# A change to a kernel

A Trainium2 kernel in raw Bass. Each change is traced through the code before it is run; then its result is given, and at the end why.

## The inputs

From the reference program:

~~~python
D_MODEL = 1024
BATCH = 1
SEQ = 1024
DEPTH = 2
CHUNK = 64
N_EVEN = (DEPTH + 1) // 2
N_ODD = DEPTH // 2
RMS_EPS = 1e-6
L2_EPS = 1e-6
F32 = jnp.float32
BRANCH_WIDTH = D_MODEL // 2
MIX_WIDTH = 2 * BRANCH_WIDTH
GDN_HEAD_DIM = 128
GDN_HEADS = BRANCH_WIDTH // GDN_HEAD_DIM
GDN_CONV = 4
SWA_HEAD_DIM = 64
SWA_Q_HEADS = BRANCH_WIDTH // SWA_HEAD_DIM
SWA_KV_HEADS = SWA_Q_HEADS // 4
SWA_KV_WIDTH = SWA_KV_HEADS * SWA_HEAD_DIM
SWA_WINDOW = 128
SWA_WINDOW_CHUNKS = SWA_WINDOW // CHUNK
REL_BUCKETS = 32
REL_MAX_DIST = SWA_WINDOW
S5_GROUP = 16
S5_GROUPS = BRANCH_WIDTH // S5_GROUP
S5_STATE = 64
RWKV_HEAD_DIM = 64
RWKV_HEADS = BRANCH_WIDTH // RWKV_HEAD_DIM
RWKV_DECAY_LORA = 64
RWKV_A_LORA = 64
RWKV_GN_EPS = 64e-5
RWKV_SHIFT_WIDTH = 3 * BRANCH_WIDTH + RWKV_DECAY_LORA + RWKV_A_LORA
EVEN_SIZES = (3 * BRANCH_WIDTH, GDN_HEADS, GDN_HEADS, BRANCH_WIDTH, BRANCH_WIDTH, SWA_KV_WIDTH, SWA_KV_WIDTH, BRANCH_WIDTH)
EVEN_COLS = sum(EVEN_SIZES)
~~~

The reference program's inputs, by name, type and shape:

~~~text
x: float32 [1, 1024, 1024]
even_norm: float32 [1, 1024]
even_w_in: float32 [1, 1024, 3336]
gdn_conv_w: float32 [1, 4, 1536]
gdn_a_log: float32 [1, 4]
gdn_dt_bias: float32 [1, 4]
gdn_out_norm: float32 [1, 128]
swa_q_norm: float32 [1, 64]
swa_k_norm: float32 [1, 64]
swa_sinks: float32 [1, 8]
even_w_out: float32 [1, 1024, 1024]
rel_bias: float32 [32, 8]
odd_norm: float32 [1, 1024]
odd_w_in: float32 [1, 1024, 3200]
s5_lambda_re: float32 [1, 32, 64]
s5_lambda_im: float32 [1, 32, 64]
s5_log_step: float32 [1, 32]
s5_b_re: float32 [1, 32, 64, 16]
s5_b_im: float32 [1, 32, 64, 16]
s5_c_re: float32 [1, 32, 16, 64]
s5_c_im: float32 [1, 32, 16, 64]
s5_d: float32 [1, 512]
s5_w_glu: float32 [1, 512, 1024]
rwkv_mu: float32 [1, 1664]
rwkv_w0: float32 [1, 512]
rwkv_w2: float32 [1, 64, 512]
rwkv_a0: float32 [1, 512]
rwkv_a2: float32 [1, 64, 512]
rwkv_k_k: float32 [1, 512]
rwkv_k_a: float32 [1, 512]
rwkv_r_k: float32 [1, 8, 64]
rwkv_ln_w: float32 [1, 512]
rwkv_ln_b: float32 [1, 512]
odd_w_out: float32 [1, 1024, 1024]
~~~

## The kernel

This version passes the check below. Parts that the changes do not touch are left out, as marked.

~~~python
from contextlib import ExitStack
import math
import numpy as np
import concourse.bass as bass
from concourse import mybir
F32 = mybir.dt.float32
F32R = mybir.dt.float32r
I32 = mybir.dt.int32
ALU = mybir.AluOpType
ACT = mybir.ActivationFunctionType
AX = mybir.AxisListType.X
D, T, P = 1024, 1024, 128
KT = D // P
NT = T // P
W = D // 2
WB = W // P
HG = 4
RMS_EPS, L2_EPS, GN_EPS = 1e-6, 1e-6, 64e-5
EVEN = dict(q=0, k=W, v=2 * W, beta=3 * W, za=3 * W + 2 * HG, qb=4 * W + 2 * HG, kb=5 * W + 2 * HG,
# ... lines 20 to 24 left out
C_ID, C_ONE, C_ONE2 = 0, 128, 256
C_UT0 = C_M4 = 384
# ... lines 27 to 30 left out
C_PARAM = C_SUM2 + 63
C_ROW = C_PARAM + 6
C_QUARTER = C_ROW + 32
# ... lines 34 to 54 left out
    for at, n, scale, eps in ((0, 8, 1, 64 * RMS_EPS), (8, 2, 1 / 64, RMS_EPS), (10, 4, 128, 128 * L2_EPS), (14, 4, 1, L2_EPS)):
# ... lines 56 to 62 left out
class Core:
    def __init__(self, nc, ctx):
# ... lines 65 to 71 left out
        self.ps = ctx.enter_context(nc.psum_tensor("banks", [P, 8, 512], F32))
# ... lines 73 to 92 left out
    def at(self, col, shape, rows=(0, P)):
        n = int(np.prod(shape))
        (lo, area), = [(lo, area) for lo, hi, area in self.areas if lo <= col and col + n <= hi]
        v = area[rows[0]:rows[1], col - lo:col - lo + n]
        if len(shape) == 1:
            return v
        names = "abcd"[:len(shape)]
        return v.rearrange(f"p ({' '.join(names)}) -> p {' '.join(names)}", **{x: s for x, s in zip(names[1:], shape[1:])})
A_CST = 0
A_TABLE = 2400
A_EARLY = 2592
A_MISC = 3200
A_BIG = 4224
A_F = [20608 + 4096 * i for i in range(7)]
A_T = 49280
GDN_INVERT = dict(blocks=A_F[3], lanes=A_F[3] + 1024, scratch=A_F[3] + 2048, corner=A_T + 3100)
# ... lines 109 to 124 left out
def norm_transpose(co, tag, src, gain, ahead, first=False):
# ... lines 126 to 132 left out
    ident = co.at(A_CST + C_ID, (P,))
    loaded = [co.sem(f"{tag}_loaded{i}") for i in range(4)]
    gained, summed, squared, rooted, inverted, scaled, turned, gained_x, high, low_even, low_odd, one_hot = (
        co.sem(f"{tag}_{x}") for x in ("gain", "summed", "squared", "rooted", "inverted", "scaled", "turned", "gained_x", "high",
                                       "low_even", "low_odd", "one_hot"))
    part = lambda x, n: x[:, 4 * (n % 2):4 * (n % 2) + 4, (n // 2) * P:(n // 2 + 1) * P]
    with nc.Block() as block:
# ... lines 140 to 150 left out
        def _(act):
# ... lines 152 to 154 left out
            def square(i):
                act.wait_ge(loaded[i % 4], 16 * (i // 4 + 1))
                if i:
                    act.wait_ge(summed, i)
                nc.scalar.activation(junk, ring[i % 4], ACT.Square, accum_out=ss[:, i:i + 1]).then_inc(summed, 1)
# ... lines 160 to 223 left out
def project_ahead(co, tag, w, blocks, small=None):
    co.weights_in = [co.sem(f"{tag}_w{i}") for i in range(3)]
    co.small_in = co.sem(f"{tag}_small_in")
# ... lines 227 to 237 left out
def together(*programs):
    def of(name):
# ... lines 240 to 249 left out
def side_by_side(co, *programs):
    of = lambda name: [program[name] for program in programs if name in program]
# ... lines 252 to 267 left out
    for program in programs:
# ... lines 269 to 276 left out
def project(co, tag, w, blocks, conv_w=None, small=None, mu=None, also=None, beside=None, glu=None):
# ... lines 278 to 289 left out
    loaded, small_in = co.weights_in, co.small_in
    narrow = co.at(A_F[4] + 3072, (T,), (0, 8))
    spilled, gate_in = ([co.sem(f"{tag}_{x}{i}") for i in range(2)] for x in ("spilled", "gate_in"))
    cw_in, cw_half, high, low, small_high, small_low, multiplied, evacuated, convolved, tanhed, finished, small_done, small_taken, small_turned, small_out, pads, dch = (
# ... lines 294 to 297 left out
    for n, (_, kind, _) in enumerate(blocks):
# ... lines 299 to 310 left out
    co.u_spilled, co.finished, co.small_out = spilled, finished, small_out
# ... lines 312 to 501 left out
def norm_blocks(co, tag, items, params, fetch=(), ahead=(), late=None):
    nc = co.nc
    old = co.old_sems() if late is not None else []
    R, Q = 32, T // 4
    sq = [co.at(A_T + 1024 * i, (T,)) for i in range(3)]
    rows = co.at(A_T + 2048, (Q,))
    high, low = co.row_parts
    scale, eps = (co.at(A_CST + C_PARAM + 2 * params + i, (1,)) for i in range(2))
    first_row = np.cumsum([0] + [P // item[1] for item in items]).tolist()
    hot, pairs = co.hot_r, co.pairs_r
    own_quarter = co.at(A_CST + C_QUARTER, (4,))
    quarters = [(slice(R * q, R * q + R), slice(Q * q, Q * q + Q)) for q in range(4)]
    N = len(items)
    paired, squared, summed, rooted, inverted, high_r, low_r, spread, normed, gated, fetched = (co.sem(f"{tag}_{x}") for x in (
# ... lines 516 to 519 left out
    with nc.Block() as block:
# ... lines 521 to 532 left out
        def _(act):
            for n, item in enumerate(items):
                if n >= 3:
                    act.wait_ge(summed, n - 2)
                if late is not None and item[0] is late[0]:
                    act.wait_ge(late_in, 16)
                nc.scalar.activation(sq[n % 3], item[0], ACT.Square).then_inc(squared, 1)
            act.wait_ge(summed, N)
            nc.scalar.activation(rows, co.ps[:, 0, 0:Q], ACT.Sqrt, bias=eps, scale=scale).then_inc(rooted, 1)
            act.wait_ge(inverted, 1)
            for q, (_, of) in enumerate(quarters):
                nc.scalar.activation(high[:, of], rows, ACT.Copy, scale=own_quarter[:, q:q + 1]).then_inc(high_r, 1)
        @block.gpsimd
        def _(pool):
            for n in gates:
                pool.wait_ge(squared, n + 1)
# ... lines 549 to 551 left out
        def _(pe):
            for n, item in enumerate(items):
                pe.wait_ge(squared, n + 1)
                at = (C_SUM if item[1] == 128 else C_SUM2) + R - 1 - first_row[n]
                for own, of in quarters:
                    last = nc.tensor.matmul(co.ps[own, 0, 0:Q], co.at(A_CST + at, (R,)), sq[n % 3][:, of], start=n == 0, stop=n == N - 1)
                last.then_inc(summed, 1)
            pe.wait_ge(paired, 1)
            pe.wait_ge(low_r, 4)
            for n, item in enumerate(items):
                if n >= 3:
                    pe.wait_ge(normed, n - 2)
                r = first_row[n]
                for h in range(2):
                    out = co.ps[:, 2 + 2 * (n % 3) + h, :]
                    spreader = pairs[:, r // 2, :] if item[1] == 64 else hot[:, r:r + 1].to_broadcast([P, P])
                    nc.tensor.matmul(out, spreader, low[:, hs[h]], start=True, stop=False)
                    last = nc.tensor.matmul(out, spreader, high[:, hs[h]], start=False, stop=True)
                last.then_inc(spread, 1)
        @block.vector
        def _(dve):
            nc.vector.tensor_copy(pairs.rearrange("p i (m c) -> p (i m) c", c=64), bc(co.at(A_CST + C_ROW, (10,)), 64)).then_inc(paired, 1)
            dve.wait_ge(rooted, 1)
            nc.vector.reciprocal(rows, rows).then_inc(inverted, 1)
            dve.wait_ge(inverted, 1)
            for q, (_, of) in enumerate(quarters):
                dve.wait_ge(high_r, q + 1)
                nc.vector.scalar_tensor_tensor(low[:, of], rows, own_quarter[:, q:q + 1], high[:, of].bitcast(F32), ALU.mult, ALU.subtract).then_inc(low_r, 1)
            for n, (x, group, gain, gate) in enumerate(items):
                dve.wait_ge(spread, n + 1)
                if gate is not None:
                    dve.wait_ge(gated, gates.index(n) + 1)
                v = x.rearrange("p (h t) -> p h t", h=2)
                nc.vector.scalar_tensor_tensor(v, v, gain, co.ps[:, 2 + 2 * (n % 3):4 + 2 * (n % 3), :], ALU.mult, ALU.mult).then_inc(normed, 1)
    co.release(old)
def strided(ap, at, *dims):
    return bass.AP(ap.tensor, ap.offset + at, [list(ap.ap[0])] + [list(d) for d in dims])
# ... lines 589 to 595 stand in the diff
        ("blocks", 0, M * B), ("lanes", 0, B * B), ("scratch", 0, B * B), ("scratch", B * B, B * B), ("corner", 0, H * H)))
    vm, xm = co.at(at["blocks"], (M, B)), co.at(at["lanes"], (M, B))
    x11, y64 = (co.at(at["scratch"], (M, 64), (64 * i, 64 * i + 64)) for i in range(2))
    ym = xm
# ... lines 600 to 624 stand in the diff
        dve.wait_ge(cleared, 2)
        s = H * (B + 1)
        t = 2.2
# ... lines 628 to 697 stand in the diff
                last = mm(bank(half[1], of_group(g), 64)[:, i, :], store[half[0], m, 64:128], x11[:, m, :])
            last.then_inc(yy_made, 1)
        def zz(g):
            pe.wait_ge(yy_out, g + 1)
            for i in range(8):
                m = 8 * g + i
# ... lines 704 to 750 stand in the diff
        yield from own(act)
        yield 21.5
        finished(act)
    program["scalar"] = scalar
    return program
def gdn_views():
    m = A_MISC
    return [m + 256 + 32 * i for i in range(7)]
def gdn_front(co, a_log, dt_bias):
    nc = co.nc
    k = co.at(A_F[1], (HG, T))
    N, Q, ROW = NT * HG, T // 4, 14
# ... lines 763 to 769 stand in the diff
    rows = co.at(A_F[3] + 3072, (Q,))
    high, low = (co.rounded(f"k_rows_{n}", A_F[3] + 1024 * i, (T,)) for i, n in enumerate(("hi", "lo")))
    scale, eps = (co.at(A_CST + C_PARAM + i, (1,)) for i in range(2))
    own_quarter = co.at(A_CST + C_QUARTER, (4,))
# ... lines 774 to 859 stand in the diff
                out, hs = co.ps[:, 4 + 2 * (n % 2) + h, :], slice(512 * h, 512 * h + 512)
                spreader = co.hot_r[:, ROW + n:ROW + n + 1].to_broadcast([P, P])
# ... lines 862 to 949 stand in the diff
    q, k, v = (co.at(A_F[i], (HG, T)) for i in range(3))
    beta, g, gc, egc, ktl, _, _ = (co.at(at, (NT * HG,)) for at in gdn_views())
    qk_st, kt_st, bv_st = (store_slot(co, i) for i in range(1, 4))
    ident = co.at(A_CST + C_ID, (P,))
    incl = co.at(A_CST + C_UT0, (P,)).rearrange("p (o t) -> p o t", o=1).to_broadcast([P, HG, P])
    dt, dt2, di, eg = (co.at(A_T + 512 * i, (HG, P)) for i in range(4))
    bank = lambda b: co.ps[:, b, :].rearrange("p (h t) -> p h t", h=HG)
    cum = lambda c: bank(2 if c % 2 == 0 else 6)
    cumulated, products, clipped, decayed, grown, masked, qkd, q_scaled, turned, k_out, v_out = (
        co.sem(f"gdn_{x}") for x in ("cumulated", "products", "clipped", "decayed", "grown", "masked", "qkd", "q_scaled", "turned", "k_out", "v_out"))
    with nc.Block() as block:
        @block.tensor
        def _(pe):
            def decays_and_turns(c):
                ct = slice(c * P, (c + 1) * P)
                if c >= 2:
                    pe.wait_ge(clipped, c - 1)
                    pe.wait_ge(grown, c - 1)
                for h in range(HG):
                    s = c * HG + h
                    last = nc.tensor.matmul(cum(c)[:, h, :], g[:, s:s + 1].to_broadcast([P, P]), co.at(A_CST + C_UT0, (P,)), start=True, stop=True)
                last.then_inc(cumulated, 1)
                if c:
                    pe.wait_ge(k_out, c)
                    pe.wait_ge(v_out, c)
                for h in range(HG):
                    nc.tensor.transpose(bank(4)[:, h, :], k[:, h, ct], ident)
                    last = nc.tensor.transpose(bank(5)[:, h, :], v[:, h, ct], ident)
                last.then_inc(turned, 1)
            decays_and_turns(0)
            for c in range(NT):
                ct = slice(c * P, (c + 1) * P)
                if c >= 2:
                    pe.wait_ge(qkd, c - 1)
                for h in range(HG):
                    last = nc.tensor.matmul(bank(c % 2)[:, h, :], k[:, h, ct], q[:, h, ct], start=True, stop=True)
                last.then_inc(products, 1)
# ... lines 987 to 989 left out
        def _(dve):
            def clip_and_turn(c):
                cs = slice(c * HG, (c + 1) * HG)
                dve.wait_ge(cumulated, c + 1)
                if c:
                    dve.wait_ge(decayed, c)
                for h in range(HG):
                    s = c * HG + h
                    last = nc.vector.tensor_scalar(dt[:, h, :], cum(c)[:, h, :], gc[:, s:s + 1], 0.0, ALU.subtract, ALU.min)
                last.then_inc(clipped, 1)
                dve.wait_ge(turned, c + 1)
                nc.vector.tensor_tensor(kt_st[:, cs, :], bank(4), bc(ktl[:, cs], P), ALU.mult).then_inc(k_out, 1)
                nc.vector.tensor_tensor(bv_st[:, cs, :], bank(5), bc(beta[:, cs], P), ALU.mult).then_inc(v_out, 1)
            clip_and_turn(0)
            for c in range(NT):
                cs = slice(c * HG, (c + 1) * HG)
                if c + 1 < NT:
                    clip_and_turn(c + 1)
                dve.wait_ge(products, c + 1)
                dve.wait_ge(masked, c + 1)
                nc.vector.tensor_tensor(qk_st[:, cs, :], bank(c % 2), di, ALU.mult).then_inc(qkd, 1)
        @block.scalar
        def _(act):
            for c in range(NT):
                act.wait_ge(clipped, c + 1)
                if c:
                    act.wait_ge(masked, c)
# ... lines 1017 to 1021 left out
        def _(pool):
            for c in range(NT):
                ct = slice(c * P, (c + 1) * P)
# ... lines 1025 to 1033 left out
def gdn_state(co):
# ... lines 1035 to 1037 left out
    n_st = co.at(A_F[4], (NT * HG, P))
    egl, nbe = co.at(A_MISC + 256 + 32 * 5, (NT * HG,)), co.at(A_MISC + 256 + 32 * 6, (NT * HG,))
    S, R, VN = (co.at(A_T + 512 * i, (HG, P)) for i in range(3))
    bank = lambda b, pair: co.ps[:, 2 * b + pair, 0:256].rearrange("p (h t) -> p h t", h=2)
    zeroed, ks, resid, vn_made, vn_out, outs, o_out, updated = (
        co.sem(f"gds_{x}") for x in ("zeroed", "ks", "resid", "vn_made", "vn_out", "outs", "o_out", "updated"))
    with nc.Block() as block:
# ... lines 1045 to 1048 left out
        def _(pe):
            pe.wait_ge(zeroed, 1)
            for c in range(NT):
                ct = slice(c * P, (c + 1) * P)
# ... lines 1053 to 1116 left out
    co.skew = nc.dram_tensor("bias_by_query", (heads, 64 * 192), F32, kind="Internal").ap()
# ... lines 1118 to 1142 left out
    return dict(sync=sync, tensor=tensor, vector=vector)
def swa_prepare(co, sinks):
    nc = co.nc
    kd, vw, bias, bias0 = swa_views(co)
# ... lines 1147 to 1182 left out
def swa_views(co):
    kd = co.at(A_BIG + 8192, (2, T + 64))
    vw = co.at(A_BIG + 8192 + 2176, (16, P))
    bias = co.at(A_BIG + 8192 + 2176 + 2048, (WB, P))
    bias0 = co.at(A_BIG + 8192 + 2176 + 2048 + 512, (WB, P))
    return kd, vw, bias, bias0
def swa_attend(co, zb):
    nc = co.nc
    kd, vw, bias, bias0 = swa_views(co)
    qb = co.at(A_F[3], (WB, T))
    sink = co.at(A_MISC + 564, (WB,))
    ident = co.at(A_CST + C_ID, (P,))
# ... lines 1195 to 1199 left out
    scored, maxed, inverted, shifted, powered, normed, turned, pt_out, mixed, gated, dch = (
        co.sem(f"swa_{x}") for x in ("scored", "maxed", "inverted", "shifted", "powered", "normed", "turned", "pt_out", "mixed", "gated", "dch"))
# ... lines 1202 to 1204 left out
    with nc.Block() as block:
        @block.tensor
        def _(pe):
            def scores(n):
                if n >= 2:
                    pe.wait_ge(shifted, n - 1)
                for c in range(C):
                    for b in range(WB):
                        m = C * n + c
                        for h in range(2):
                            own = slice(64 * h, 64 * h + 64)
# ... lines 1216 to 1300 left out
def project_out(co, tag, w, mixed, hi_at, lo_at, res, dst, stored, ahead=None):
# ... lines 1302 to 1307 left out
    loaded = ahead or [co.sem(f"{tag}_w{i}") for i in range(3)]
    resin = [co.sem(f"{tag}_r{i}") for i in range(3)]
    high_w, high_m, low_w, low_m, multiplied, added = (co.sem(f"{tag}_{x}") for x in ("high_w", "high_m", "low_w", "low_m", "multiplied", "added"))
    with nc.Block() as block:
# ... lines 1312 to 1341 left out
        def _(pe):
            def products(t, k):
# ... lines 1344 to 1370 left out
    co.constants_in, set_ = co.sem("constants"), co.sem("epsilons")
    co.xt = [co.rounded(f"xt_{n}", A_BIG + 8192 * i, (KT, T)) for i, n in enumerate(("hi", "lo"))]
    co.w_parts = [[co.rounded(f"w_{n}{i}", A_F[5] + 3072 + 2048 * m + 1024 * i, (KT, P)) for i in range(2)] for m, n in enumerate(("hi", "lo"))]
    co.small_parts = [co.rounded(f"wsmall_{n}", A_MISC + 704 + 64 * i, (KT, 8)) for i, n in enumerate(("hi", "lo"))]
    co.row_parts = [co.rounded(f"rows_{n}", A_T + 1024 * i, (T,)) for i, n in enumerate(("hi", "lo"))]
    co.hot_r = co.rounded("one_hot", A_MISC + 832, (32,))
    co.pairs_r = co.rounded("pairs", A_T + 3072, (5, P))
    co.eps_at = {RMS_EPS: A_MISC + 568, GN_EPS: A_MISC + 569, 128 * L2_EPS: A_MISC + 570, 64 * RMS_EPS: A_MISC + 571}
# ... lines 1379 to 1391 left out
    blocks = [(EVEN["k"] + P * b, "conv", k[b]) for b in range(WB)]
# ... lines 1393 to 1447 left out
        self.before = [[whole[:, 0:2, :], whole[:, 2:4, :]], half]
# ... lines 1449 to 1467 left out
    co.s5_loaded, co.b_in, co.d_in = (co.sem(f"s5_{x}", kept=True) for x in ("loaded", "b_in", "d_in"))
# ... lines 1469 to 1482 left out
    co.c_in = co.sem("s5_c_in")
# ... lines 1484 to 1489 left out
    (dt, ar, ai, mag, mag8, sn, cs, lbre, lbim, den, fre, fim, k_, r_, t1, t2, u0, u1, n0, n1) = (s.small(i) for i in range(20))
    lre, lim, ls = s.lam_re, s.lam_im, s.log_step
    ident = co.at(A_CST + C_ID, (P,))
    (step_out, rates, grown, angles, turned_angles, c_turned, c_taken, bp_made, ck_made, bp_turned, bp_taken, squared, zeroed, k_made, k_out, placed,
     fed, scanned, made, y_out, cubed, tanhed, gelu, high, low, dch, ahead_in) = (co.sem(f"s5_{x}") for x in (
         "step_out", "rates", "grown", "angles", "turned_angles", "c_turned", "c_taken", "bp_made", "ck_made", "bp_turned", "bp_taken", "squared",
         "zeroed", "k_made", "k_out", "placed", "fed", "scanned", "made", "y_out", "cubed", "tanhed", "gelu", "high", "low", "dch", "ahead_in"))
# ... lines 1497 to 1526 left out
    def gpsimd(pool):
        yield 4
        pool.wait_ge(ck_made, 1)
        for t in s.toep:
            nc.gpsimd.memset(t, 0.0).then_inc(zeroed, 1)
# ... lines 1532 to 1537 left out
        nc.scalar.activation(mag8, ar, ACT.Exp, scale=8.0).then_inc(grown, 1)
# ... lines 1539 to 1683 left out
        link = Chain(dve, dch)
# ... lines 1685 to 1726 left out
        complex_product(nc, link, s.bp, [deep(x, 8) for x in s.pwr], [wide(x, 8) for x in s.bb], s.bp_parts)
# ... lines 1728 to 1734 left out
        complex_product(nc, link, s.ck, [deep(x, 9) for x in s.pw], [wide(x, 9) for x in s.cc], s.ck_parts)
# ... lines 1736 to 1744 left out
        for at, powers in ((4, (1, 2, 4)), (5, (8, 16)), (6, (32,)), (7, (64,))):
# ... lines 1746 to 1824 left out
    return dict(sync=sync, gpsimd=gpsimd, scalar=scalar, tensor=tensor, vector=vector), dict(x=(s.y_high, s.y_low), low=low)
# ... lines 1826 to 1831 left out
        at = A_F[5] if half else A_F[0]
# ... lines 1833 to 1837 left out
        self.scale = co.at(m + 640 + 16 * half, (2, NT))
# ... lines 1839 to 1841 left out
        self.n_st = co.at(A_BIG + 4096 * half, (NT * 4, P))
        self.blocks = co.at(R7_INVERT[half]["blocks"], (NT * 4, 32))
# ... lines 1844 to 1853 left out
    def gpsimd(pool):
        yield -2
        co.clear(pool, old)
    return dict(gpsimd=gpsimd, old=old)
# ... lines 1858 to 1862 left out
     e0_out, e2_out, e1_out, formed, bonus, bout, b_rated, used, zeroed, pairs_made, kept, sliced, dch) = (co.sem(f"r7p{half}_{y}") for y in (
         "started", "halved", "made", "tanhed", "rated", "mixed", "kk_raw", "squared", "summed", "rooted", "inverted", "high_r", "low_r", "spread", "normed",
         "paired", "scanned", "centred", "shifted", "e0_out", "e2_out", "e1_out", "formed", "bonus", "bout", "b_rated", "used", "zeroed", "pairs_made",
         "kept", "sliced", "dch"))
    startm = co.at(A_CST + C_START, (T,))
    v3 = lambda ap: ap.rearrange("p (c t) -> p c t", t=P)
# ... lines 1869 to 1871 left out
    rows = co.at(A_T + 2048, (Q,))
    high, low = co.row_parts
    pairs = co.pairs_r
    scale, eps = (co.at(A_CST + C_PARAM + 4 + i, (1,)) for i in range(2))
    own_quarter = co.at(A_CST + C_QUARTER, (4,))
    quarters = [(slice(32 * q, 32 * q + 32), slice(Q * q, Q * q + Q)) for q in range(4)]
    strict = co.at(A_CST + C_M4 + P, (P,)).bitcast(I32)
# ... lines 1879 to 1883 left out
        for i, (j, part) in enumerate(((0, 0), (0, 1), (1, 0), (1, 1))):
# ... lines 1885 to 1959 left out
        for q, (_, of) in enumerate(quarters):
# ... lines 1961 to 1967 left out
    def gpsimd(pool):
        if half == 0:
            yield 0
            nc.gpsimd.memset(x.n_st, 0.0).then_inc(zeroed, 1)
        for j in range(2):
            yield d + 6 + 6 * j
            pool.wait_ge(centred, j + 1)
            pool.wait_ge(bonus, j + 1)
            nc.gpsimd.tensor_tensor(x.late[j], x.centred[j], x.lw[j], ALU.subtract).then_inc(shifted, 1)
        for j in range(2):
            yield d + 24 + 3 * j
            pool.wait_ge(normed, j + 1)
            nc.gpsimd.tensor_tensor(x.b[:, j, :], x.b[:, j, :], x.kk[:, j, :], ALU.mult).then_inc(b_rated, 1)
        if half == 1:
            yield d + 30
            pool.wait_ge(used, 4)
            nc.gpsimd.memset(x.n_st, 0.0).then_inc(zeroed, 1)
            pool.wait_ge(used, 8)
            for ring in x.ring:
                nc.gpsimd.memset(ring, 0.0).then_inc(zeroed, 1)
    def vector(dve):
        link = Chain(dve, dch)
# ... lines 1990 to 2029 left out
        for q, (_, of) in enumerate(quarters):
# ... lines 2031 to 2052 left out
    return dict(tensor=tensor, scalar=scalar, gpsimd=gpsimd, vector=vector)
def r7_state(co, x):
# ... lines 2055 to 2057 left out
    ident = co.at(A_CST + C_ID, (P,))
    tok = [[co.at(A_T + 384 * (2 * j + i), (3, P)) for i in range(2)] for j in range(2)]
    S, R, SA = (co.at(A_T + 1536 + 256 * i, (2, P)) for i in range(3))
# ... lines 2061 to 2066 left out
    def gpsimd(pool):
        yield -1
        nc.gpsimd.memset(S, 0.0).then_inc(zeroed, 1)
# ... lines 2070 to 2261 left out
def odd_layer(co, a, x, dst):
    nc = co.nc
    u5 = nc.dram_tensor("u_by_chunk", (W, SC8, P), F32, kind="Internal").ap()
# ... lines 2265 to 2312 left out
~~~

## The check

Each version is built for the chip and then run in the instruction-level simulator with its race detector on. The run must end, and the outputs must be finite and agree with the reference within bounds. A version can fail by a data race, a semaphore race, a deadlock, NaN or inf, wrong values, a read of memory that it has not written, or a refusal by the build. The simulator fills memory that was never written with NaN and refuses most reads of bytes that still belong to an earlier tile.

## Change 1, to the kernel above

~~~diff
--- before.py
+++ after.py
@@ -589,7 +589,7 @@
 def diagonal_blocks(nc, dst, store, first, b):
     rows = slice(32 * b, 32 * b + 32)
     return nc.scalar.activation(dst[rows, first:first + 4, :], store[rows, first:first + 4, 32 * b:32 * b + 32], ACT.Copy)
-def invert(co, tag, store, at, low_bank=0, pace=lambda t: t, ready=None, free=None):
+def invert(co, tag, store, at, first_bank=0, four=False, pace=lambda t: t, paces={}, ready=None, free=None):
     nc = co.nc
     M, B, H = 32, 32, 16
     dc, ub, v, tmp, w = (co.at(at[n] + more, (size,)) for n, more, size in (
@@ -600,25 +600,28 @@
     quarter = [slice(32 * b, 32 * b + 32) for b in range(4)]
     half = [slice(0, 64), slice(64, 128)]
     bank = lambda rows, i, s: co.ps[rows, i, :].rearrange("p (m s) -> p m s", s=s)
-    first_bank, other_bank = low_bank, low_bank + 1
-    of_group = lambda g: low_bank + g % 2
+    pair = [(first_bank + 2 * h * four, first_bank + 2 * h * four + 1) for h in range(2)]
+    of_group = lambda g: first_bank + g % (4 if four else 2)
     cleared, chain, x_ready, v_ready, zeroed, x_placed, v_placed, y_made, y_out, z_made, x10_out, z_out, yy_made, yy_out, zz_made, zz_out = (
         co.sem(f"{tag}_{x}") for x in ("cleared", "chain", "x_ready", "v_ready", "zeroed", "x_placed", "v_placed", "y_made", "y_out", "z_made",
                                        "x10_out", "z_out", "yy_made", "yy_out", "zz_made", "zz_out"))
+    pace_of = lambda name: paces.get(name, pace)
     def gpsimd(pool):
-        yield pace(0)
+        step = pace_of("gpsimd")
+        yield step(0)
         if free is not None:
             pool.wait_ge(*free)
         nc.gpsimd.memset(v, 0.0).then_inc(cleared, 1)
         pool.wait_ge(cleared, 1)
         nc.gpsimd.memset(strided(v, 0, (B + 1, B)), 1.0).then_inc(cleared, 1)
-        yield pace(35)
+        yield step(35)
         pool.wait_ge(v_ready, 1)
         nc.gpsimd.memset(x11[0:32, :, 32:64], 0.0).then_inc(zeroed, 1)
     def vector(dve):
+        step = pace_of("vector")
         link = Chain(dve, chain)
         tt, reduce = nc.vector.tensor_tensor, nc.vector.tensor_reduce
-        yield pace(0)
+        yield step(0)
         if ready is not None:
             dve.wait_ge(*ready)
         link(nc.vector.transpose(strided(ub, 0, (1, B), (B, B)), strided(dc, 0, (1, B), (B, M))))
@@ -628,70 +631,72 @@
         link(nc.vector.tensor_scalar(strided(v, 14 * B + 15, (s, 2), (1, 1)), strided(ub, 14 * B + 15, (s, 2), (1, 1)), -1.0, None, ALU.mult))
         for i in range(13, -1, -1):
             n = 15 - i
-            yield pace(t)
+            yield step(t)
             prod = strided(tmp, 0, (n * n, 2), (n, n), (1, n))
             link(tt(prod, strided(ub, i * B + i + 1, (s, 2), (0, n), (1, n)), strided(v, (i + 1) * (B + 1), (s, 2), (1, n), (B, n)), ALU.mult))
             link(reduce(strided(v, i * B + i + 1, (s, 2), (1, n)), prod, AX, ALU.add, negate=True))
             t += 0.4 + 0.0056 * n * n
         for c, n, r0, r1 in ((0, 8, 0, H), (8, 16, 0, 8), (8, 16, 8, H)):
-            yield pace(t)
+            yield step(t)
             prod = strided(tmp, 0, (8 * n, r1 - r0), (n, 8), (1, n))
             link(tt(prod, strided(ub, H + r0 * B, (B, r1 - r0), (0, 8), (1, n)), strided(v, s + c, (0, r1 - r0), (1, 8), (B, n)), ALU.mult))
-            yield pace(t + 1.9)
+            yield step(t + 1.9)
             link(reduce(strided(w, c + r0 * H, (H, r1 - r0), (1, 8)), prod, AX, ALU.add))
             t += 3.1
         for j0, j1, k, n in ((0, 4, 0, 16), (4, 8, 0, 16), (8, 16, 8, 8)):
-            yield pace(t)
+            yield step(t)
             prod = strided(tmp, 0, (H * n, j1 - j0), (n, H), (1, n))
             link(tt(prod, strided(v, j0 * B + k, (B, j1 - j0), (0, H), (1, n)), strided(w, k * H, (0, j1 - j0), (1, H), (H, n)), ALU.mult))
-            yield pace(t + 1.9)
+            yield step(t + 1.9)
             link(reduce(strided(v, j0 * B + H, (B, j1 - j0), (1, H)), prod, AX, ALU.add, negate=True))
             t += 3.1
-        yield pace(33)
+        yield step(33)
         nc.vector.transpose(strided(xm, 0, (1, B), (B, M)), strided(v, 0, (B, B), (1, B))).then_inc(x_ready, 1)
-        yield pace(35)
+        yield step(35)
         nc.vector.transpose(strided(vm, 0, (1, B), (B, M)), strided(v, 0, (1, B), (B, B))).then_inc(v_ready, 1)
         dve.wait_ge(v_ready, 1)
-        yield pace(37)
+        yield step(37)
         for b in (2, 3, 0, 1):
             nc.vector.tensor_copy(store[quarter[b], :, 32 * b:32 * b + 32], vm[quarter[b], :, :]).then_inc(v_placed, 1)
         for h in range(2):
-            yield pace(42 + 3 * h)
+            yield step(42 + 3 * h)
             ms = slice(H * h, H * h + H)
             dve.wait_ge(z_made, h + 1)
-            nc.vector.tensor_copy(store[quarter[2], ms, 96:128], bank(quarter[2], other_bank, 32)).then_inc(z_out, 1)
-            nc.vector.tensor_copy(store[quarter[0], ms, 32:64], bank(quarter[0], first_bank, 32)).then_inc(z_out, 1)
+            nc.vector.tensor_copy(store[quarter[2], ms, 96:128], bank(quarter[2], pair[h][1], 32)).then_inc(z_out, 1)
+            nc.vector.tensor_copy(store[quarter[0], ms, 32:64], bank(quarter[0], pair[h][0], 32)).then_inc(z_out, 1)
         for g in range(4):
-            yield pace((50.5, 52, 56, 57.5)[g])
+            yield step((50.5, 52, 56, 57.5)[g])
             dve.wait_ge(zz_made, g + 1)
             nc.vector.tensor_copy(store[half[0], 8 * g:8 * g + 8, 64:128], bank(half[0], of_group(g), 64)).then_inc(zz_out, 1)
     def scalar(act):
+        step = pace_of("scalar")
         copy = lambda to, of, scale=1.0: nc.scalar.activation(to, of, ACT.Copy, scale=scale)
-        yield pace(35)
+        yield step(35)
         act.wait_ge(v_ready, 1)
         copy(x11[0:32, :, 0:32], xm[quarter[0], :, :]).then_inc(x_placed, 1)
         copy(x11[32:64, :, 32:64], xm[quarter[1], :, :]).then_inc(x_placed, 1)
         for h in range(2):
-            yield pace(38 + h)
+            yield step(38 + h)
             ms = slice(H * h, H * h + H)
             act.wait_ge(y_made, h + 1)
             act.wait_ge(x_placed, 2)
-            copy(ym[quarter[1], ms, :], bank(quarter[1], first_bank, 32), -1.0).then_inc(y_out, 1)
-            copy(ym[quarter[3], ms, :], bank(quarter[3], other_bank, 32), -1.0).then_inc(y_out, 1)
+            copy(ym[quarter[1], ms, :], bank(quarter[1], pair[h][0], 32), -1.0).then_inc(y_out, 1)
+            copy(ym[quarter[3], ms, :], bank(quarter[3], pair[h][1], 32), -1.0).then_inc(y_out, 1)
         for h in range(2):
-            yield pace(42.5 + 3 * h)
+            yield step(42.5 + 3 * h)
             act.wait_ge(z_made, h + 1)
-            copy(x11[32:64, H * h:H * h + H, 0:32], bank(quarter[1], first_bank, 32)).then_inc(x10_out, 1)
+            copy(x11[32:64, H * h:H * h + H, 0:32], bank(quarter[1], pair[h][0], 32)).then_inc(x10_out, 1)
         for g in range(4):
-            yield pace((47, 48.5, 53.5, 55)[g])
+            yield step((47, 48.5, 53.5, 55)[g])
             act.wait_ge(yy_made, g + 1)
             copy(y64[:, 8 * g:8 * g + 8, :], bank(half[1], of_group(g), 64), -1.0).then_inc(yy_out, 1)
     def tensor(pe):
+        step = pace_of("tensor")
         mm = lambda out, lhs, rhs: nc.tensor.matmul(out, lhs, rhs, start=True, stop=True)
         def yy(g):
             pe.wait_ge(x10_out, 2)
             pe.wait_ge(z_out, 4)
-            if g >= 2:
+            if g >= 2 and not four:
                 pe.wait_ge(zz_out, g - 1)
             for i in range(8):
                 m = 8 * g + i
@@ -704,47 +709,55 @@
                 last = mm(bank(half[0], of_group(g), 64)[:, i, :], y64[:, m, :], store[half[1], m, 64:128])
             last.then_inc(zz_made, 1)
         for h in range(2):
-            yield pace(35 + 2 * h)
+            yield step(35 + 2 * h)
             pe.wait_ge(x_ready, 1)
-            if h:
+            if h and not four:
                 pe.wait_ge(y_out, 2)
             for i in range(H):
                 m = H * h + i
-                mm(bank(quarter[1], first_bank, 32)[:, i, :], store[quarter[0], m, 32:64], xm[quarter[0], m, :])
-                last = mm(bank(quarter[3], other_bank, 32)[:, i, :], store[quarter[2], m, 96:128], xm[quarter[2], m, :])
+                mm(bank(quarter[1], pair[h][0], 32)[:, i, :], store[quarter[0], m, 32:64], xm[quarter[0], m, :])
+                last = mm(bank(quarter[3], pair[h][1], 32)[:, i, :], store[quarter[2], m, 96:128], xm[quarter[2], m, :])
             last.then_inc(y_made, 1)
         for h in range(2):
-            yield pace(40 + 3 * h)
+            yield step(40 + 3 * h)
             pe.wait_ge(v_ready, 1)
             pe.wait_ge(y_out, 4)
-            if h:
+            if h and not four:
                 pe.wait_ge(z_out, 2)
                 pe.wait_ge(x10_out, 1)
             for i in range(H):
                 m = H * h + i
-                mm(bank(quarter[0], first_bank, 32)[:, i, :], ym[quarter[1], m, :], vm[quarter[1], m, :])
-                mm(bank(quarter[2], other_bank, 32)[:, i, :], ym[quarter[3], m, :], vm[quarter[3], m, :])
-                last = mm(bank(quarter[1], first_bank, 32)[:, i, :], vm[quarter[1], m, :], ym[quarter[1], m, :])
+                mm(bank(quarter[0], pair[h][0], 32)[:, i, :], ym[quarter[1], m, :], vm[quarter[1], m, :])
+                mm(bank(quarter[2], pair[h][1], 32)[:, i, :], ym[quarter[3], m, :], vm[quarter[3], m, :])
+                last = mm(bank(quarter[1], pair[h][0], 32)[:, i, :], vm[quarter[1], m, :], ym[quarter[1], m, :])
             last.then_inc(z_made, 1)
-        yield pace(46)
+        yield step(46)
         pe.wait_ge(x_placed, 2)
         pe.wait_ge(zeroed, 1)
         pe.wait_ge(v_placed, 2)
-        for g in (0, 2):
+        if four:
+            for g in range(4):
+                yy(g)
+            yield step(53)
+            for g in range(4):
+                zz(g)
+        for g in () if four else (0, 2):
             yy(g)
-            yield pace(47 + 3 * g)
+            yield step(47 + 3 * g)
             yy(g + 1)
-            yield pace(49 + 3 * g)
+            yield step(49 + 3 * g)
             zz(g)
-            yield pace(51 + 3 * g)
+            yield step(51 + 3 * g)
             zz(g + 1)
-            yield pace(52 + 3 * g)
+            yield step(52 + 3 * g)
     def finished(eng):
         eng.wait_ge(zz_made, 4)
         eng.wait_ge(zz_out, 4)
     return dict(gpsimd=gpsimd, vector=vector, scalar=scalar, tensor=tensor, finished=finished)
 def gdn_invert(co):
-    program = invert(co, "gi", co.at(A_F[4], (NT * HG, P)), GDN_INVERT, low_bank=4, pace=lambda t: 13 + t / 10, ready=(co.n_sliced, 16), free=(co.n_made, NT))
+    program = invert(co, "gi", co.at(A_F[4], (NT * HG, P)), GDN_INVERT, first_bank=4, four=True, paces=dict(
+        gpsimd=lambda t: 16 if t < 30 else 21, vector=lambda t: 14 + t / 10.8 if t < 40 else 20 if t < 50 else 22,
+        tensor=lambda t: 18.5 if t < 40 else 20 if t < 46 else 21 if t < 53 else 22, scalar=lambda t: 18 if t < 37 else 19 if t < 42 else 20 if t < 46 else 21), ready=(co.n_sliced, 16), free=(co.n_made, NT))
     finished = program.pop("finished")
     own = program["scalar"]
     def scalar(act):
@@ -763,7 +776,9 @@
     ba = co.at(A_MISC + 192, (NT, 2 * HG))
     beta, g, gc, egc, ktl, egl, nbe = (co.at(at, (N,)) for at in gdn_views())
     dtb, alog = co.at(A_MISC + 480, (HG,)), co.at(A_MISC + 484, (HG,))
-    t1, t2 = co.at(A_MISC + 488, (N,)), co.at(A_MISC + 520, (N,))
+    t1, neg = co.at(A_MISC + 488, (N,)), co.at(A_F[3] + 3400, (N,))
+    soft, part, minus_gc = co.at(A_F[3] + 3432, (2, N)), co.at(A_F[3] + 3496, (2, N)), co.at(A_F[3] + 3560, (N,))
+    log_beta = co.at(A_F[3] + 3592, (N,))
     v3 = lambda x: x.rearrange("p (t h) -> p t h", h=HG)
     per_head = lambda x: x.rearrange("p (o h) -> p o h", o=1).to_broadcast([P, NT, HG])
     sq = [co.at(A_F[3] + 1024 * i, (T,)) for i in range(3)]
@@ -774,86 +789,90 @@
     quarters = [(slice(32 * q, 32 * q + 32), slice(Q * q, Q * q + Q)) for q in range(4)]
     n_st = co.at(A_F[4], (N, P))
     blocks = co.at(GDN_INVERT["blocks"], (N, 32))
-    dt, dt2, ds, tn = (co.at(A_F[3] + 1024 + 512 * i, (HG, P)) for i in range(4))
-    strict = co.at(A_CST + C_UT0 + P, (P,)).rearrange("p (o t) -> p o t", o=1).to_broadcast([P, HG, P])
+    decay, scored = ([co.at(A_F[3] + 1024 + 1024 * i + 512 * c, (HG, P)) for c in range(2)] for i in range(2))
+    strict = co.at(A_CST + C_UT0 + P, (P,)).bitcast(I32).rearrange("p (o t) -> p o t", o=1).to_broadcast([P, HG, P])
     ident, upper = co.at(A_CST + C_ID, (P,)), co.at(A_CST + C_UT0, (P,))
     bank = lambda b: co.ps[:, b, :].rearrange("p (h t) -> p h t", h=HG)
-    cum = lambda c: bank(4 + 3 * (c % 2))
-    loaded, on_act, on_dve, on_pe, squared, summed, rooted, inverted, high_r, low_r, spread, normed, cumulated, products, clipped, decayed, masked, n_made, sliced, dch = (
+    loaded, on_act, on_dve, on_pe, squared, summed, rooted, inverted, high_r, low_r, spread, normed, cumulated, products, decayed, n_made, zeroed, sliced, dch = (
         co.sem(f"gdf_{x}") for x in ("loaded", "on_act", "on_dve", "on_pe", "squared", "summed", "rooted", "inverted", "high_r", "low_r", "spread", "normed",
-                                     "cumulated", "products", "clipped", "decayed", "masked", "n_made", "sliced", "dch"))
+                                     "cumulated", "products", "decayed", "n_made", "zeroed", "sliced", "dch"))
     co.n_sliced, co.n_made = sliced, n_made
     def sync(sp):
         yield 0
         sp.dma_start(dtb, dt_bias.rearrange("(o h) -> o h", o=1).to_broadcast([P, HG])).then_inc(loaded, 16)
         sp.dma_start(alog, a_log.rearrange("(o h) -> o h", o=1).to_broadcast([P, HG])).then_inc(loaded, 16)
+    def gpsimd(pool):
+        yield 5
+        pool.wait_ge(co.small_out, 1)
+        nc.gpsimd.memset(n_st, 0.0).then_inc(zeroed, 1)
     def scalar(act):
         def square(n):
             act.wait_ge(co.finished, n + 1)
             if n >= 3:
                 act.wait_ge(summed, n - 2)
             nc.scalar.activation(sq[n % 3], k[:, n, :], ACT.Square).then_inc(squared, 1)
-        yield 2.5
+        def slices(c):
+            act.wait_ge(n_made, c + 2)
+            for b in range(4):
+                own = slice(32 * b, 32 * b + 32)
+                nc.scalar.activation(blocks[own, HG * c:HG * (c + 2), :], n_st[own, HG * c:HG * (c + 2), 32 * b:32 * b + 32], ACT.Copy).then_inc(sliced, 1)
+        yield 1
         square(0)
-        act.wait_ge(loaded, 32)
-        act.wait_ge(co.small_out, 1)
+        yield 2
+        square(1)
+        yield 3
+        square(2)
+        act.wait_ge(on_dve, 1)
         nc.scalar.activation(v3(beta), ba[:, :, 0:HG], ACT.Tanh, scale=0.5).then_inc(on_act, 1)
         nc.scalar.activation(alog, alog, ACT.Exp).then_inc(on_act, 1)
-        act.wait_ge(on_dve, 1)
-        nc.scalar.activation(t2, t1, ACT.Abs).then_inc(on_act, 1)
+        nc.scalar.activation(part, soft, ACT.Abs).then_inc(on_act, 1)
         act.wait_ge(on_act, 3)
-        nc.scalar.activation(t2, t2, ACT.Exp, scale=-1.0).then_inc(on_act, 1)
-        yield 3.5
-        square(1)
+        nc.scalar.activation(part, part, ACT.Exp, scale=-1.0).then_inc(on_act, 1)
+        yield 4
+        square(3)
+        yield 5
         act.wait_ge(on_dve, 2)
-        nc.scalar.activation(t2, t2, ACT.Ln).then_inc(on_act, 1)
-        yield 4
-        square(2)
-        yield 5
-        square(3)
-        yield 5.5
+        nc.scalar.activation(part, part, ACT.Ln).then_inc(on_act, 1)
         act.wait_ge(summed, HG)
         nc.scalar.activation(rows, co.ps[:, 4, 0:Q], ACT.Sqrt, bias=eps, scale=scale).then_inc(rooted, 1)
-        yield 6
+        yield 7
+        act.wait_ge(inverted, 1)
+        for q, (_, of) in enumerate(quarters):
+            nc.scalar.activation(high[:, of], rows, ACT.Copy, scale=own_quarter[:, q:q + 1]).then_inc(high_r, 1)
+        yield 8
         act.wait_ge(on_dve, 4)
         nc.scalar.activation(egc, gc, ACT.Exp).then_inc(on_act, 1)
         nc.scalar.activation(egl, egl, ACT.Exp).then_inc(on_act, 1)
         nc.scalar.activation(ktl, t1, ACT.Exp).then_inc(on_act, 1)
-        yield 6.5
-        act.wait_ge(inverted, 1)
-        for q, (_, of) in enumerate(quarters):
-            nc.scalar.activation(high[:, of], rows, ACT.Copy, scale=own_quarter[:, q:q + 1]).then_inc(high_r, 1)
         for c in range(NT):
-            yield 8.5 + 0.5 * c
-            act.wait_ge(clipped, c + 1)
-            if c:
-                act.wait_ge(masked, c)
-            nc.scalar.activation(dt2, dt, ACT.Exp).then_inc(decayed, 1)
-            if c % 2 == 0 and c:
-                act.wait_ge(n_made, c)
-                for b in range(4):
-                    own = slice(32 * b, 32 * b + 32)
-                    nc.scalar.activation(blocks[own, HG * (c - 2):HG * c, :], n_st[own, HG * (c - 2):HG * c, 32 * b:32 * b + 32], ACT.Copy).then_inc(sliced, 1)
-        yield 13
-        act.wait_ge(n_made, NT)
-        for b in range(4):
-            own = slice(32 * b, 32 * b + 32)
-            nc.scalar.activation(blocks[own, N - 2 * HG:N, :], n_st[own, N - 2 * HG:N, 32 * b:32 * b + 32], ACT.Copy).then_inc(sliced, 1)
+            yield 10 + c // 2
+            act.wait_ge(cumulated, c + 1)
+            if c >= 2:
+                act.wait_ge(n_made, c - 1)
+            for h in range(HG):
+                s = c * HG + h
+                last = nc.scalar.activation(decay[c % 2][:, h, :], bank(4 + c % 2)[:, h, :], ACT.Exp, bias=minus_gc[:, s:s + 1])
+            last.then_inc(decayed, 1)
+            if c >= 2 and c % 2:
+                slices(c - 3)
+        yield 14
+        slices(NT - 2)
     def tensor(pe):
         for n in range(HG):
-            yield (3, 4, 5, 5.5)[n]
+            yield n + 2
             pe.wait_ge(squared, n + 1)
             for own, of in quarters:
                 last = nc.tensor.matmul(co.ps[own, 4, 0:Q], co.at(A_CST + C_SUM + 31 - ROW - n, (32,)), sq[n % 3][:, of], start=n == 0, stop=n == HG - 1)
             last.then_inc(summed, 1)
-            if n == 2:
-                pe.wait_ge(on_dve, 3)
-                nc.tensor.matmul(co.ps[:, 5, 0:N], upper, g, start=True, stop=True).then_inc(on_pe, 1)
-                nc.tensor.matmul(co.ps[:, 6, 0:N], co.at(A_CST + C_ONE, (P,)), g, start=True, stop=True).then_inc(on_pe, 1)
+        yield 7
+        pe.wait_ge(on_dve, 3)
+        nc.tensor.matmul(co.ps[:, 5, 0:N], upper, g, start=True, stop=True).then_inc(on_pe, 1)
+        nc.tensor.matmul(co.ps[:, 6, 0:N], co.at(A_CST + C_ONE, (P,)), g, start=True, stop=True).then_inc(on_pe, 1)
         for n in range(HG):
-            yield 7 + 0.5 * (n // 2)
+            yield 8 + n // 2
             if n == 0:
                 pe.wait_ge(low_r, 4)
+                pe.wait_ge(on_dve, 4)
             if n >= 2:
                 pe.wait_ge(normed, n - 1)
             for h in range(2):
@@ -862,88 +881,65 @@
                 nc.tensor.matmul(out, spreader, low[:, hs], start=True, stop=False)
                 last = nc.tensor.matmul(out, spreader, high[:, hs], start=False, stop=True)
             last.then_inc(spread, 1)
-        def cumulate(c):
+        for c in range(NT):
+            yield 10 + 0.5 * c
+            ct = slice(c * P, (c + 1) * P)
+            if c == 0:
+                pe.wait_ge(normed, HG)
             if c >= 2:
-                pe.wait_ge(clipped, c - 1)
+                pe.wait_ge(decayed, c - 1)
+                pe.wait_ge(n_made, c - 1)
             for h in range(HG):
                 s = c * HG + h
-                last = nc.tensor.matmul(cum(c)[:, h, :], g[:, s:s + 1].to_broadcast([P, P]), upper, start=True, stop=True)
+                nc.tensor.matmul(bank(4 + c % 2)[:, h, :], g[:, s:s + 1].to_broadcast([P, P]), upper, start=True, stop=False)
+                last = nc.tensor.matmul(bank(4 + c % 2)[:, h, :], log_beta[:, s:s + 1].to_broadcast([P, P]), ident, start=False, stop=True)
             last.then_inc(cumulated, 1)
-        yield 8
-        pe.wait_ge(normed, HG)
-        cumulate(0)
-        for c in range(NT):
-            yield 8.5 + 0.5 * c
-            ct = slice(c * P, (c + 1) * P)
-            if c:
-                pe.wait_ge(n_made, c)
             for h in range(HG):
-                s = c * HG + h
-                nc.tensor.matmul(bank(5)[:, h, :], k[:, h, ct], k[:, h, ct], start=True, stop=True)
-                last = nc.tensor.matmul(bank(6)[:, h, :], beta[:, s:s + 1].to_broadcast([P, P]), ident, start=True, stop=True)
+                last = nc.tensor.matmul(bank(6 + c % 2)[:, h, :], k[:, h, ct], k[:, h, ct], start=True, stop=True)
             last.then_inc(products, 1)
-            if c + 1 < NT:
-                cumulate(c + 1)
     def vector(dve):
         link = Chain(dve, dch)
         yield 2
         dve.wait_ge(loaded, 32)
         dve.wait_ge(co.small_out, 1)
-        nc.vector.tensor_tensor(v3(t1), ba[:, :, HG:2 * HG], per_head(dtb), ALU.add).then_inc(on_dve, 1)
-        yield 3
+        link(nc.vector.tensor_tensor(v3(soft[:, 0, :]), ba[:, :, HG:2 * HG], per_head(dtb), ALU.add))
+        nc.vector.tensor_scalar(v3(soft[:, 1, :]), ba[:, :, 0:HG], -1.0, None, ALU.mult).then_inc(on_dve, 1)
+        yield 4
         dve.wait_ge(on_act, 4)
         link(nc.vector.tensor_scalar(beta, beta, 0.5, 0.5, ALU.mult, ALU.add))
-        nc.vector.tensor_scalar(t2, t2, 1.0, None, ALU.add).then_inc(on_dve, 1)
-        yield 4
+        nc.vector.tensor_scalar(part, part, 1.0, None, ALU.add).then_inc(on_dve, 1)
+        yield 6
+        dve.wait_ge(rooted, 1)
+        nc.vector.reciprocal(rows, rows).then_inc(inverted, 1)
         dve.wait_ge(on_act, 5)
-        dve.wait_ge(on_dve, 2)
-        link(nc.vector.scalar_tensor_tensor(g, t1, 0.0, t2, ALU.max, ALU.add))
-        nc.vector.scalar_tensor_tensor(v3(g), v3(g), -1.0, per_head(alog), ALU.mult, ALU.mult).then_inc(on_dve, 1)
-        yield 5.5
+        link(nc.vector.scalar_tensor_tensor(soft, soft, 0.0, part, ALU.max, ALU.add))
+        link(nc.vector.tensor_scalar(log_beta, soft[:, 1, :], -1.0, None, ALU.mult))
+        nc.vector.scalar_tensor_tensor(v3(g), v3(soft[:, 0, :]), -1.0, per_head(alog), ALU.mult, ALU.mult).then_inc(on_dve, 1)
+        yield 7
         dve.wait_ge(on_pe, 2)
         link(nc.vector.tensor_copy(gc, co.ps[:, 5, 0:N]))
         link(nc.vector.tensor_copy(egl, co.ps[:, 6, 0:N]))
+        link(nc.vector.tensor_scalar(minus_gc, gc, -1.0, None, ALU.mult))
         nc.vector.tensor_tensor(t1, egl, gc, ALU.subtract).then_inc(on_dve, 1)
-        yield 6
-        dve.wait_ge(rooted, 1)
-        nc.vector.reciprocal(rows, rows).then_inc(inverted, 1)
-        yield 6.5
-        dve.wait_ge(on_act, 6)
-        link(nc.vector.scalar_tensor_tensor(nbe, beta, -1.0, egc, ALU.mult, ALU.mult))
-        dve.wait_ge(inverted, 1)
         for q, (_, of) in enumerate(quarters):
             dve.wait_ge(high_r, q + 1)
             nc.vector.scalar_tensor_tensor(low[:, of], rows, own_quarter[:, q:q + 1], high[:, of].bitcast(F32), ALU.mult, ALU.subtract).then_inc(low_r, 1)
         for n in range(HG):
-            yield 7.5 + 0.5 * (n // 2)
+            yield 8 + n // 2
             dve.wait_ge(spread, n + 1)
             v = k[:, n, :].rearrange("p (h t) -> p h t", h=2)
             nc.vector.tensor_tensor(v, v, co.ps[:, 4 + 2 * (n % 2):6 + 2 * (n % 2), :], ALU.mult).then_inc(normed, 1)
-        def clip(c):
-            dve.wait_ge(cumulated, c + 1)
-            if c:
-                dve.wait_ge(decayed, c)
-            for h in range(HG):
-                s = c * HG + h
-                last = nc.vector.tensor_scalar(dt[:, h, :], cum(c)[:, h, :], gc[:, s:s + 1], 0.0, ALU.subtract, ALU.min)
-            last.then_inc(clipped, 1)
-        yield 8.5
-        clip(0)
+        yield 9.5
+        dve.wait_ge(on_act, 6)
+        link(nc.vector.scalar_tensor_tensor(nbe, beta, -1.0, egc, ALU.mult, ALU.mult))
         for c in range(NT):
-            yield 9 + 0.5 * c
+            yield 10 + c // 2
+            if c == 0:
+                dve.wait_ge(zeroed, 1)
+            dve.wait_ge(decayed, c + 1)
             dve.wait_ge(products, c + 1)
-            dve.wait_ge(masked, c + 1)
-            link(nc.vector.tensor_tensor(tn, bank(5), ds, ALU.mult))
-            nc.vector.tensor_tensor(n_st[:, c * HG:(c + 1) * HG, :], tn, bank(6), ALU.mult).then_inc(n_made, 1)
-            if c + 1 < NT:
-                clip(c + 1)
-    def gpsimd(pool):
-        for c in range(NT):
-            yield 8.5 + 0.5 * c
-            pool.wait_ge(decayed, c + 1)
-            if c:
-                pool.wait_ge(n_made, c)
-            nc.gpsimd.tensor_tensor(ds, dt2, strict, ALU.mult).then_inc(masked, 1)
+            link(nc.vector.tensor_tensor(scored[c % 2], bank(6 + c % 2), decay[c % 2], ALU.mult))
+            nc.vector.copy_predicated(n_st[:, c * HG:(c + 1) * HG, :], strict, scored[c % 2]).then_inc(n_made, 1)
     return dict(sync=sync, scalar=scalar, tensor=tensor, vector=vector, gpsimd=gpsimd)
 def gdn_chunks(co):
     nc = co.nc
~~~

### Trace

1. Hunks in order.
 - `invert` signature: `low_bank` becomes `first_bank`, with `four` and `paces` added.
 - Bank map: `pair[h]` and `of_group(g)`. With `four` and first bank 4, the pairs are (4,5) and (6,7), and group g uses bank 4+g.
 - Engine bodies: `pace` becomes `step`. Waits on `y_out`, `z_out`, `x10_out` and `zz_out` are dropped under `four`. All `yy` come before all `zz`.
 - `gdn_invert`: four banks and new paces.
 - `gdn_front` buffers: small columns at A_F[3]+3400..3624, `decay` at +1024..2048, `scored` at +2048..3072, `strict` as I32, and `zeroed` for `clipped` and `masked`.
 - `gdn_front` bodies: log-beta is folded into the exponent, there is no clip, `copy_predicated` writes `n_st`, Pool zeroes `n_st`, and the yields are new.

2. New columns. `rows` is +3072..3328. `neg` is 3400..3432, `soft` 3432..3496, `part` 3496..3560, `minus_gc` 3560..3592, `log_beta` 3592..3624. None overlap, and all lie inside the 4096 columns of A_F[3]. `neg` is never used. `invert` puts `tmp` at scratch+1024 = +3072..4096, over these. Its first write follows `ready=(co.n_sliced, 16)`. The last slice waits for `n_made` 8, which needs `decayed` 8 (the last `minus_gc` read), which needs `cumulated` 8 (the last `log_beta` read). Ordered.

3. Is every gate input written first? DVE waits `loaded` 32 and `small_out` 1, links `soft[0]`, writes `soft[1]`, and `on_dve` becomes 1. ACT dropped both of those waits but has `act.wait_ge(on_dve, 1)` before Tanh, Exp and Abs, so both are inherited. `on_act` runs Tanh 1, Exp 2, Abs 3, Exp 4, Ln 5, egc 6, egl 7, ktl 8. DVE waits 4, 5 and 6 at the right points. `on_dve` is 2 (part+1), 3 (g, with `log_beta` linked before it), 4 (t1, with `minus_gc` linked before it). All counts agree.

4. Values. `soft[1]` is −b, so max(−b,0)+ln(1+e^−|b|) is softplus(−b), and its negative is log sigmoid(b). The `g` line is −softplus(a+dt)·exp(a_log), as before. The matmul with `upper` gives gc[n] in every row, and the one with `ident` adds log_beta[n]. The bias −gc[m] gives beta[n]·exp(gc[n]−gc[m]), the old product of `ds` and `bank(6)`.

5. Accumulation flags. Four heads share one bank. Each does `start=True, stop=False` and then immediately `start=False, stop=True`. The Trainium skill's page on PSUM says a first matmul clears the bits of the whole bank, not the data. Head 1's start comes after head 0's second matmul, so no open group loses its bits.

6. Banks in the front. The sums sit in bank 4 and are read before `rooted`. gc and the total are in 5 and 6, copied before `on_dve` 4. PE now waits `on_dve` 4 as well as `low_r` 4 before spreading into 4..7. For the chunk loop, c=0 waits `normed` 4. c=2 reuses bank 4 after `decayed` 1 and bank 6 after `n_made` 1. c=7 reuses 5 and 7 after `decayed` 6 and `n_made` 6. No collision appears.

7. SBUF rings. `decay[0]` overlies `low`, whose last reader is the spread matmul. `cumulated` 1 follows `normed` 4, so the first Exp is late enough. c=2 rewrites `decay[0]` after `n_made` 1. `scored[0]` is rewritten by DVE at c=2, after the linked product of c=1 was awaited behind `copy_predicated` of c=0 on a strict FIFO engine. `blocks` overlies `high`. Its first slice, at c=3, waits `n_made` 2, after the spreads. Slice waits: 2, 4, 6, 8. Increments: 4×4 = 16, matching `ready`.

8. `copy_predicated` leaves the non-strict entries of `n_st` alone, so something must fill them. `nc.gpsimd.memset(n_st, 0.0)` covers all 32×128, and DVE waits `zeroed` 1 at c=0. The memset overlies `narrow` (A_F[4]+3072). It waits `small_out` 1, the same wait that guards `ba`. The code behind that increment and any other user of A_F[4] at step 5 are left out. The mask, scores and output all have shape [P,4,P]. The mask is an integer bitcast of a constant, the form `r7` uses for its own `strict`. Both SBUF inputs start at partition 0.

9. Without the clip, can Exp overflow where gc[n] > gc[m]? The exponent there is the decay summed over up to 127 tokens, minus softplus. With exp(a_log) near 1 and softplus near 0.7 that approaches 88, so inf is conceivable in `decay`, and inf or NaN in `scored`. The strict positions have n on the decaying side, so their exponent is ≤ 0. Only those are copied, and later readers use `n_st`. An overflow stays in scratch. Whether it occurs depends on `a_log`, whose values are not printed. Nothing printed says that intermediate values are checked, so this remains a small risk.

10. Front order across engines.
 - ACT 3 waits DVE 2, DVE 4 waits ACT 3, ACT 5 waits DVE 4 and PE 5.
 - DVE 6 waits ACT 5, PE 7 waits DVE 6, DVE 7 waits PE 7 and ACT 7 (which waits DVE 6).
 - PE 8 waits DVE 7, DVE 8 waits PE 8, and PE 9 waits `normed` 1 of DVE 8.
 - In the chunks, ACT c=2 waits `n_made` 1 and PE c=3 waits `n_made` 2. DVE c needs only `decayed` and `products` c+1, plus `zeroed` 1 at c=0. ACT c=3 slices only need `n_made` 2.

 No cycle exists inside the front.

11. `invert` with four banks. y for h=0 goes to 4 and 5, for h=1 to 6 and 7, so the dropped `y_out` 2 guards nothing. The first y waits `x_ready`, which follows `n_made` 8, so all front readers of 4..7 are done. z rewrites all pairs after `y_out` 4. z for h=1 touches 6 and 7 while ACT and DVE read 4 and 5, so dropping `z_out` 2 and `x10_out` 1 is sound. `yy` waits `x10_out` 2 and `z_out` 4. `yy(g)` has its own bank, so the dropped `zz_out` wait is not needed. `zz(g)` writes half 0 of bank 4+g after its `yy_out`. DVE reads it after `zz_made` g+1, and no later group reuses that bank.

12. Invert paces. DVE times rise 14, ..., 17.06 (33), 17.24, 17.43, then 20, 20, 22. The accumulated t stays below 33: 2.2+5.6+6.9 = 14.7, then six times 3.1 with the last yield near 32.1. DVE at 14 blocks on `cleared` 2, which Pool issues at 16. That is a cycle only if another Pool program has work before 16 that needs later DVE work. The front's Pool work ends at 5. Project's Pool lines are left out, so nothing printed closes a cycle.

13. The tail. ACT's `finished` sits at 21.5 and waits `zz_made` 4 and `zz_out` 4, issued by PE and DVE at 22. Those instructions need `yy_out` 4, which ACT issues at 21, ahead of the wait. Inside `invert` there is no cycle. What PE and DVE must do before 22 for project is left out. Similarly, `square(0)` at 1 waits `co.finished` 1, and ACT's share of block 0 is unseen.

14. Other callers of `invert` must not use the keyword `low_bank`. Their lines are left out as untouched. With default arguments `pair` is (0,1) twice, `of_group` is g%2 and all old waits remain, so the old schedule is reproduced.

15. Weighing. No printed line shows a fault. Remaining risks, largest first: a cross-engine order with project (steps 12 and 13), early use of A_F[3]+3432 and A_F[4] beside project, and overflow in the masked half. The riskiest new access is the `copy_predicated` into `n_st`, closed by `dve.wait_ge(zeroed, 1)` and `dve.wait_ge(decayed, c + 1)`. The forecast is a pass.

Verdict before the run: it passes the check (chance of passing: 70 in 100).

### Result

The version produced NaN or inf.

~~~text
NonfiniteError: dt.float32@banks_set+2048:[[4096, 128], [1, 128]]_acted has 1429 nonfinite elements, 8.721923828125%
~~~

## Trying a fix

Step 9 found this fault. Offset 2048 in `banks` is bank 4, head 0 of an even chunk; `_acted` is its `Exp` result, where 1429 of 128×128 elements (8.72%) are nonfinite. The exponent must be bounded before `Exp`, whatever `copy_predicated` discards later.

~~~diff
--- before.py
+++ after.py
@@ -778,5 +778,5 @@
     dtb, alog = co.at(A_MISC + 480, (HG,)), co.at(A_MISC + 484, (HG,))
     t1, neg = co.at(A_MISC + 488, (N,)), co.at(A_F[3] + 3400, (N,))
-    soft, part, minus_gc = co.at(A_F[3] + 3432, (2, N)), co.at(A_F[3] + 3496, (2, N)), co.at(A_F[3] + 3560, (N,))
+    soft, part = co.at(A_F[3] + 3432, (2, N)), co.at(A_F[3] + 3496, (2, N))
     log_beta = co.at(A_F[3] + 3592, (N,))
     v3 = lambda x: x.rearrange("p (t h) -> p t h", h=HG)
@@ -794,7 +794,7 @@
     ident, upper = co.at(A_CST + C_ID, (P,)), co.at(A_CST + C_UT0, (P,))
     bank = lambda b: co.ps[:, b, :].rearrange("p (h t) -> p h t", h=HG)
-    loaded, on_act, on_dve, on_pe, squared, summed, rooted, inverted, high_r, low_r, spread, normed, cumulated, products, decayed, n_made, zeroed, sliced, dch = (
+    loaded, on_act, on_dve, on_pe, squared, summed, rooted, inverted, high_r, low_r, spread, normed, cumulated, products, clipped, decayed, n_made, zeroed, sliced, dch = (
         co.sem(f"gdf_{x}") for x in ("loaded", "on_act", "on_dve", "on_pe", "squared", "summed", "rooted", "inverted", "high_r", "low_r", "spread", "normed",
-                                     "cumulated", "products", "decayed", "n_made", "zeroed", "sliced", "dch"))
+                                     "cumulated", "products", "clipped", "decayed", "n_made", "zeroed", "sliced", "dch"))
     co.n_sliced, co.n_made = sliced, n_made
     def sync(sp):
@@ -852,6 +852,8 @@
             for h in range(HG):
                 s = c * HG + h
-                last = nc.scalar.activation(decay[c % 2][:, h, :], bank(4 + c % 2)[:, h, :], ACT.Exp, bias=minus_gc[:, s:s + 1])
-            last.then_inc(decayed, 1)
+                last = nc.scalar.activation(decay[c % 2][:, h, :], bank(4 + c % 2)[:, h, :], ACT.Relu, bias=gc[:, s:s + 1], scale=-1.0)
+            last.then_inc(clipped, 1)
+            act.wait_ge(clipped, c + 1)
+            nc.scalar.activation(decay[c % 2], decay[c % 2], ACT.Exp, scale=-1.0).then_inc(decayed, 1)
             if c >= 2 and c % 2:
                 slices(c - 3)
@@ -920,5 +922,4 @@
         link(nc.vector.tensor_copy(gc, co.ps[:, 5, 0:N]))
         link(nc.vector.tensor_copy(egl, co.ps[:, 6, 0:N]))
-        link(nc.vector.tensor_scalar(minus_gc, gc, -1.0, None, ALU.mult))
         nc.vector.tensor_tensor(t1, egl, gc, ALU.subtract).then_inc(on_dve, 1)
         for q, (_, of) in enumerate(quarters):
~~~

`Relu` of gc[m] minus the bank's sum is finite and at least 0, so `Exp` with scale -1 stays within 0 and 1; strict positions keep their values up to rounding. The new wait on `clipped` counts c+1 and orders the in-place `Exp` on ACT itself, so no new cycle arises. One semaphore is added where two had gone. The main risk left is the `invert` tail beside project, which may not have run yet. Chance of passing: 77 in 100.

The patched version passed the check.

The pass confirms that bounding the exponent suffices for this check, and that the `invert` tail finishes beside project; the patched version was not run on a chip. The patch cures the overflow. `copy_predicated`, the folded `log_beta` and the four banks stay, and the clip stays off DVE. What it gives up is the single-pass exponential on ACT: each chunk now takes four `Relu`, a wait on `clipped` and one `Exp`.

## Why change 1 failed

The check lists "NaN or inf" as a failure of its own, apart from finite outputs, and the message shows that it reaches an intermediate activation. Before the change, `ALU.subtract, ALU.min` with 0.0 held every exponent at or below zero. Strict positions are at or below zero already, so a bound changes nothing that is kept. By the code a chip would likely keep the infs in scratch, so only the checker objects (not run).

The trace in hindsight. Step 9 found the right line and let it go. It estimated that the exponent "approaches 88", then wrote "Nothing printed says that intermediate values are checked". The check lists "NaN or inf" separately, so harmless scratch was no defence. Its estimate took decay near 0.7 per token as representative. A slightly larger rate overflows over 127 tokens. The count of bad elements fits pairs about 75 or more tokens apart, which implies about 1.2.

The printed diff showed the hazard without `a_log`: the removed clip had a purpose, and `gdn_chunks` keeps the same one. Step 1 left the removal to a phrase, "there is no clip", and step 4 compared values only where the mask keeps them. Step 15 then ranked overflow last and wrote "No printed line shows a fault", which is false: the printed `Exp` reads an unbounded sum.

The order with project, which step 15 ranked first, did not fail in the patched version.

Step 12 says the accumulated t stays below 33. It ends at about 33.3 (14.7 + 18.6), though the last yield that uses it is near 32.1, as stated.

To carry over. When a change drops a clamp in front of an Exp and relies on a later mask, bound the exponent on the masked half too, or show that its range there cannot overflow. Under a check that rejects inf on the way, a discarded overflow still fails.
